# A change to a kernel

A Trainium2 kernel in raw Bass. Each change is traced through the code before it is run; then its result is given, and at the end why.

## The inputs

From the reference program:

~~~python
D_MODEL = 1024
BATCH = 1
SEQ = 128
DEPTH = 2
DEC_BATCH = 1
DEC_SEQ = 256
PAST_LEN = 128
GRID_W = 64
N_EVEN = (DEPTH + 1) // 2
N_ODD = DEPTH // 2
H_A = 4
DK_A = D_MODEL // 16
DV_A = D_MODEL // 8
GK_RANK = 16
GATE_TEMP = 16.0
H_B = 4
DK_B = D_MODEL // 16
DV_B = D_MODEL // 8
CHUNK = 64
REC_SIZES = (H_A * DK_A, H_A * DK_A, H_A * DV_A, H_A * DV_A, H_B * DK_B, H_B * DK_B, H_B * DV_B, H_B * DV_B, 2 * GK_RANK, 4 * H_B)
REC_IN = sum(REC_SIZES)
REC_OUT = H_A * DV_A + H_B * DV_B
HY_ORDER = 2
HY_EMB = 33
HY_BANDS = (HY_EMB - 1) // 2
HY_FFN = 64
HY_TARGET = 1e-2
HY_FAST_PCT = 0.3
HY_SLOW_PCT = 1.5
HY_MAX_DECAY = abs(math.log(HY_TARGET)) / HY_FAST_PCT
HY_MIN_DECAY = abs(math.log(HY_TARGET)) / HY_SLOW_PCT
N_GROUPS = 4
EXP_PER_GROUP = 4
N_EXPERTS = N_GROUPS * EXP_PER_GROUP
TOP_K = 2
D_EXPERT = D_MODEL // 2
N_MOD = 6
POS_THETA = 10000.0
EPS = 1e-6
kernel_name = 'hybrid_prefix_diffusion_gla_mlstm_hyena_hmoe'
~~~

The reference program's inputs, by name, type and shape:

~~~text
x_prompt: float32 [1, 128, 1024]
x_sample: float32 [1, 256, 1024]
state_gla: float32 [1, 1, 2, 4, 64, 128]
state_mlstm_c: float32 [1, 1, 2, 4, 64, 128]
state_mlstm_n: float32 [1, 1, 2, 4, 64]
state_mlstm_m: float32 [1, 1, 2, 4]
c: float32 [1, 1024]
c_ctx: float32 [1024]
norm1_w: float32 [2, 1024]
norm2_w: float32 [2, 1024]
norm_f_w: float32 [1024]
ada_w: float32 [2, 1024, 6144]
ada_b: float32 [2, 6144]
rec_w_in: float32 [1, 1024, 3120]
gla_gk_w: float32 [1, 2, 16, 256]
gla_gk_b: float32 [1, 2, 256]
mlstm_gate_b: float32 [1, 2, 2, 4]
gla_norm_w: float32 [1, 128]
mlstm_norm_w: float32 [1, 128]
rec_w_out: float32 [1, 1024, 1024]
hy_w_in: float32 [1, 1024, 3072]
hy_conv_w: float32 [1, 3, 3072]
hy_f_w1: float32 [1, 33, 64]
hy_f_b1: float32 [1, 64]
hy_f_freq1: float32 [1, 64]
hy_f_w2: float32 [1, 64, 64]
hy_f_b2: float32 [1, 64]
hy_f_freq2: float32 [1, 64]
hy_f_w3: float32 [1, 64, 4096]
hy_f_bias: float32 [1, 2, 1024]
hy_w_out: float32 [1, 1024, 1024]
moe_w_group: float32 [2, 1024, 4]
moe_b_group: float32 [2, 4]
moe_w_router: float32 [2, 1024, 16]
moe_b_router: float32 [2, 16]
moe_w_gate: float32 [2, 16, 1024, 512]
moe_w_up: float32 [2, 16, 1024, 512]
moe_w_down: float32 [2, 16, 512, 1024]
~~~

## The kernel

This version passes the check below. Parts that the changes do not touch are left out, as marked.

~~~python
import math
from contextlib import ExitStack
import numpy as np
import concourse.bass as bass
from concourse import mybir
F32 = mybir.dt.float32
U32 = mybir.dt.uint32
I32 = mybir.dt.int32
ALU = mybir.AluOpType
ACT = mybir.ActivationFunctionType
AX = mybir.AxisListType
P = 128
# ... lines 13 to 15 left out
T = LP + LS
# ... lines 17 to 46 left out
def tables():
# ... lines 48 to 85 left out
    return dict(t_common=common, t_rec=rec, t_hy=hy, t_emb=np.ascontiguousarray(emb), t_decay=dec, t_pos=pos)
def build(nc, A, O):
    ctx = ExitStack()
    with ctx:
# ... lines 90 to 92 left out
        def S(name):
            if name not in semaphores:
                semaphores[name] = ctx.enter_context(nc.semaphore(name))
            return semaphores[name]
# ... lines 97 to 125 left out
                self.at, self.high = 0, 0
            def get(self, n, high=False, parts=P):
                if high:
                    a, self.high = self.high, self.high + n
                    assert self.high <= 2 * SLOT, self.high
                    return ring[0:parts, 4:6, :].rearrange("p a b -> p (a b)")[:, a:a + n]
                a, self.at = self.at, self.at + n
                assert self.at <= WORK, self.at
                return work[0:parts, a:a + n]
        bank_uses = [0] * 8
        jobs = {}
        turn = [0]
        def claim(key, bank=None, keep=()):
            if bank is None:
                while turn[0] % 8 in keep:
                    turn[0] += 1
                bank = turn[0] % 8
                turn[0] += 1
            bank_uses[bank] += 1
            jobs[key] = (bank, bank_uses[bank])
            return bank
        bank_full = [S(f"bank{b}_full") for b in range(8)]
        bank_free = [S(f"bank{b}_free") for b in range(8)]
        def bank(key):
            return ps[jobs[key][0]]
        def opened(eng, key):
            b, use = jobs[key]
            if use > 1:
                eng.wait_ge(bank_free[b], use - 1)
        def full(eng, key):
            b, use = jobs[key]
            eng.wait_ge(bank_full[b], use)
        def done(ins, key):
            ins.then_inc(bank_full[jobs[key][0]], 1)
        def free(ins, key):
            ins.then_inc(bank_free[jobs[key][0]], 1)
        claim("vec", 7)
        ADA_BANK = 6
        def claim_ada(l, pair):
            claim(("adam", l, pair), ADA_BANK)
            claim(("adac", l, pair), ADA_BANK)
        for j in range(NT):
            for hf in range(2):
                claim(("x", j, hf), (2 * j + hf) % 5)
        MODS = ["rec", "moe0", "hy", "moe1"]
        UMODS = ["rec", "hy"]
        claim(("ss", "rec"), 5)
        for l in range(2):
            for pair in range(3):
                claim_ada(l, pair)
# ... lines 176 to 185 stand in the diff
            for j in range(NT):
                claim((n, j), keep=held)
        for k in range(4):
            claim(("keT", k), keep=held)
        for d in range(2):
            for j in range(NT):
                claim(("A", d, j), keep=held)
        for d in range(2):
            claim(("kv", d, 0), keep=held)
        for d in range(2):
            claim(("kv", d, 1), keep=held)
        for j in range(NT):
            claim(("oa", j), keep=held)
        claim("mtok", keep=held)
        held = (ADA_BANK, 7)
        claim("qk0", 7)
        claim("kbt", keep=held)
        for h in range(H):
            claim(("qk", h), keep=held)
            for d in range(2):
                claim(("nM", d, h), keep=held)
        for d in range(2):
            claim(("C", d))
        for j in range(NT):
            for d in range(2):
                for hp in range(2):
                    claim(("num", j, d, hp))
        claim("shw", 7)
        for j in range(NT):
            for hf in range(2):
                claim(("mixT", j, hf), 2 * j + hf)
        claim(("rt", 0), 7)
        claim(("rs", 0), 6)
        for m in range(DC):
            claim(("ro", m), m % 6)
            if m == 2:
                claim("f1", 5)
            if m == 5:
                claim("f2", 1)
        KEEP_AT = list(range(8, 14))
        def claim_moe(l):
            claim(("rtt", l), 1)
            for j in range(NT):
                for hf in range(2):
                    claim(("xt", l, j, hf), (2, 3, 4, 5, 6, 0)[2 * j + hf])
            claim(("pos", l), 7)
            for p in range(NE):
                for h in range(2):
                    claim((l, p, "X", h), 6 + h)
                if l == 1 and p - 1 in KEEP_AT:
# ... lines 236 to 299 left out
        REC_ORDER = [(0, ("qka", 3)), (3, ("qkb", 3)), (1, ("va", 2)), (4, ("vb", 2)), (2, ("ra", 2)), (5, ("ob", 2))]
# ... lines 301 to 354 left out
        qkb = a.get(4 * T).rearrange("p (m t) -> p m t", m=4)
# ... lines 356 to 358 left out
        trec = a.get(10 * P)
        mneg = [trec[:, 0:512], trec[:, 512:1024]]
        amask = [trec[:, 1024:1152].bitcast(U32), trec[:, 1152:1280].bitcast(U32)]
        wg = trec.rearrange("p (k n) -> p k n", k=DC)
# ... lines 363 to 559 left out
                    load(item)
                    for n in range(4):
                        sp.dma_start(ring[64:65, 0, n * D:(n + 1) * D], A["hy_f_bias"][0, n // 2:n // 2 + 1, :]).then_inc(S("w3_row_loaded"), 16)
                store(NE - 2)
                store(NE - 1)
                overflow_sp(l)
                for j in range(NT):
                    sp.wait_ge(S(f"token_rows_{j}"), 32 * (l + 1))
            def overflow_sp(l):
                sp.wait_ge(S("overflow_flag"), l + 1)
                over = sp.value_load(flag[0:1, 0:1], min_val=0, max_val=T + CAP - CAP2)
                with sp.If(over > CAP):
                    sp.nop().then_inc(S(f"over{l}_y_stored"), 16)
                    sp.wait_ge(S(f"over{l}_x_ready"), 1)
                    for c in range(OVF):
                        with sp.Fori(0, NE) as e:
                            n = e + NE * c
                            sp.wait_ge(S(f"over{l}_y_stored"), 16 * n + 16)
                            sp.dma_start(ug[:, 0, :], x_dram[ROWS:, :].rearrange("(e s) d -> e s d", s=P)[e + c * NE]).then_inc(S(f"over{l}_rows"), 16)
                            for kind in range(3):
                                k = 8 if kind < 2 else 4
                                sp.dma_start(ring[:, 1 + kind, :].rearrange("p (k n) -> p k n", k=k),
                                             moe_src(l, kind, e)).then_inc(S(f"over{l}_loaded"), 16)
                            sp.wait_ge(S(f"over{l}_y"), n + 1)
                            sp.dma_start(y_dram[ROWS:, :].rearrange("(e s) d -> e s d", s=P)[e + c * NE],
                                         yov).then_inc(S(f"over{l}_y_stored"), 16)
                    sp.wait_ge(S(f"over{l}_y_stored"), 16 * NE * OVF + 16)
                with sp.Else():
                    sp.nop()
                sp.nop()
            sp.dma_start(x_in[:, 0, :], A["x_prompt"][0]).then_inc(S("x_loaded"), 16)
            sp.dma_start(x_in[:, 1:3, :], A["x_sample"][0].rearrange("(j p) d -> p j d", p=P)).then_inc(S("x_loaded"), 16)
            sp.dma_start(pos_in, A["t_pos"].rearrange("(j p) d -> p j d", p=P)).then_inc(S("x_loaded"), 16)
            for item in order:
                if item[0] == "load":
                    load(item)
                else:
                    moe_loads(item[1])
            for j in range(NT):
                sp.wait_ge(S("out_rows"), j + 1)
                dst = O[0][0] if j == 0 else O[1][0, (j - 1) * P:j * P, :]
                sp.dma_start(dst, x_out[:, j, :]).then_inc(S("y_out_stored"), 16)
            sp.wait_ge(S("y_out_stored"), 16 * NT)
        @block.gpsimd
        def _(pool):
            def clear(ap, name):
                pool.memset(ap, 0.0).then_inc(S(name), 1)
            clear(wg, "wg_cleared")
            clear(zeros[:], "zeros_cleared")
            clear(gkw, "gkw_cleared")
# ... lines 610 to 616 stand in the diff
            pool.dma_start(wg[:, :, 0:32], w_in[:, :, base - 32:base]).then_inc(S("wg_loaded"), 16)
            for q in range(4):
                typ, d = q // 2, q % 2
                pool.dma_start(wg[:, :, 32 + 32 * q:36 + 32 * q],
                               w_in[:, :, base + 8 * d + 4 * typ:base + 8 * d + 4 * typ + 4]).then_inc(S("wg_loaded"), 16)
            pool.wait_ge(S("gkw_cleared"), 1)
            for d in range(2):
                pool.dma_start(gkw[16 * d:16 * d + 16, 256 * d:256 * d + 256], A["gla_gk_w"][0, d]).then_inc(S("rec_small_loaded"), 16)
            pool.wait_ge(S("mcol_cleared"), 1)
            for d in range(2):
                for typ in range(2):
                    pool.dma_start(mcol[32 * d:32 * d + 4, typ:typ + 1],
                                   A["mlstm_gate_b"][0, d, typ].rearrange("(h o) -> h o", o=1)).then_inc(S("rec_small_loaded"), 16)
                pool.dma_start(mcol[32 * d:32 * d + 4, 2:3],
                               A["state_mlstm_m"][0, 0, d].rearrange("(h o) -> h o", o=1)).then_inc(S("rec_small_loaded"), 16)
            pool.dma_start(m0b, A["state_mlstm_m"][0, 0].rearrange("d h -> (d h)").partition_broadcast(P)).then_inc(S("rec_small_loaded"), 16)
            pool.dma_start(gnw[:, 0:DV], A["gla_norm_w"][0].partition_broadcast(P)).then_inc(S("rec_small_loaded"), 16)
            pool.dma_start(gnw[:, DV:], A["mlstm_norm_w"][0].partition_broadcast(P)).then_inc(S("rec_small_loaded"), 16)
            for d in range(2):
                for kc in range(2):
# ... lines 637 to 650 stand in the diff
                pool.dma_start(x_dram[a0:a0 + p_ * n, :].rearrange("(p a) (h n) -> p (a h) n", p=p_, n=512),
                               bc(zeros[0:p_].unsqueeze(1), [p_, 2 * n, 512])).then_inc(S("x_rows_cleared"), 16)
            pool.wait_ge(S("gla_exp"), 2)
            evacuated(pool, ("qka", 3))
            for d in range(2):
                pool.tensor_tensor(ek[:, 2 * d:2 * d + 2, :], ek[:, 2 * d:2 * d + 2, :], qka[:, 2:4, :],
                                   ALU.mult).then_inc(S("ke"), 1)
            for d in range(2):
                evacuated(pool, ("kv", d, 0))
                for kc in range(2):
                    pool.dma_start(O[2][0, 0, d, 2 * kc:2 * kc + 2].rearrange("h k v -> (h k) v"), S1[:, d, kc, :]).then_inc(S("states_stored"), 16)
            pool.wait_ge(S("qin_exp"), 8)
            evacuated(pool, ("qkb", 1))
            for d in range(2):
                pool.tensor_tensor(qin[:, d, :, :], qin[:, d, :, :], qkb[:, 0:2, P:T], ALU.mult).then_inc(S("qin"), 1)
            for d in range(2):
                evacuated(pool, ("C", d))
                for kc in range(2):
                    pool.dma_start(O[3][0, 0, d, 2 * kc:2 * kc + 2].rearrange("h k v -> (h k) v"), Cout[:, d, kc * 129:kc * 129 + DV]).then_inc(S("states_stored"), 16)
                    pool.dma_start(O[4][0, 0, d, 2 * kc:2 * kc + 2].rearrange("h (k o) -> (h k) o", o=1), Cout[:, d, kc * 129 + DV:kc * 129 + DV + 1]).then_inc(S("states_stored"), 16)
                at = (LP - 1, 0)[d]
                pool.wait_ge(S("m_rows"), 1)
                pool.dma_start(O[5][0, 0, d].rearrange("(h o) -> h o", o=1), g36[32 * d:32 * d + 4, 2, at:at + 1]).then_inc(S("states_stored"), 16)
            pool.wait_ge(S("states_stored"), 16 * 14)
            full(pool, ("mixT", NT - 1, 1))
            for dst, src in (
                (embT, A["t_emb"]), (hw1, A["hy_f_w1"][0]), (hw2, A["hy_f_w2"][0]),
                (fprm[:, 0:1], A["hy_f_b1"].rearrange("o (n c) -> (o n) c", c=1)),
                (fprm[:, 1:2], A["hy_f_freq1"].rearrange("o (n c) -> (o n) c", c=1)),
                (fprm[:, 2:3], A["hy_f_b2"].rearrange("o (n c) -> (o n) c", c=1)),
                (fprm[:, 3:4], A["hy_f_freq2"].rearrange("o (n c) -> (o n) c", c=1)),
            ):
                pool.dma_start(dst, src).then_inc(S("hy_small_loaded"), 16)
            pool.dma_start(thy, A["t_hy"]).then_inc(S("dft_loaded"), 16)
            pool.dma_start(dcy, A["t_decay"].rearrange("(j p) n -> p j n", p=P)).then_inc(S("decay_loaded"), 16)
            pool.memset(h2T[64:65, :], 0.0).then_inc(S("h2_row"), 1)
            pool.wait_ge(S("h2_row"), 1)
            for a0, _ in SEQS:
                pool.memset(h2T[64:65, a0:a0 + 1], 1.0).then_inc(S("h2_row"), 1)
            def shift_rows(l):
                pool.wait_ge(S("mod_rows_stored"), 32 * (l + 1))
                pool.wait_ge(S("h2_row"), 3)
                pool.dma_start(shift_in[:, 0:2, :].rearrange("p v d -> p (v d)"),
                               shift_dram[l].rearrange("v d -> (v d)").partition_broadcast(P)).then_inc(S("mod_rows_loaded"), 16)
                pool.dma_start(shift_in[:, 2, :], A["ada_b"][l, 3 * D:4 * D].partition_broadcast(P)).then_inc(S("mod_rows_loaded"), 16)
                pool.wait_ge(S("mod_rows_loaded"), 32 * (l + 1))
                for v in range(2):
                    pool.tensor_tensor(shift_bc[:, v, :].rearrange("p (k m r) -> p m r k", k=DC, m=DC),
                                       shift_in[:, v, :].rearrange("p (m r k) -> p m r k", m=DC, k=DC),
                                       shift_in[:, 2, :].rearrange("p (m r k) -> p m r k", m=DC, k=DC), ALU.add).then_inc(S("mod_rows_ready"), 1)
# ... lines 701 to 771 left out
        def _(act):
# ... lines 773 to 779 left out
                (vrows[0:8, 0, :], A["c_ctx"].rearrange("(a b) -> a b", b=P)),
                (vrows[8:16, 0, :], A["c"].rearrange("o (a b) -> (o a) b", b=P)),
                (vrows[16:32, 0, :], A["norm1_w"].rearrange("l (a b) -> (l a) b", b=P)),
                (vrows[32:48, 0, :], A["norm2_w"].rearrange("l (a b) -> (l a) b", b=P)),
                (vrows[48:56, 0, :], A["norm_f_w"].rearrange("(a b) -> a b", b=P)),
                (vrows[56:60, 0, :], A["gla_gk_b"].rearrange("o d (a b) -> (o d a) b", b=P)),
                (vrows[0:96, 1, :], A["ada_b"].rearrange("l (a b) -> (l a) b", b=P)),
                (vrows[0:72, 2, :], A["hy_conv_w"].rearrange("o t (a b) -> (o t a) b", b=P)),
            ):
                act.dma_start(dst, src).then_inc(S("vec_rows_loaded"), 16)
            act.preload_act_table(ACT.Silu)
            def ada_rows(l, pair):
                full(act, ("adam", l, pair))
                if l or pair:
                    full(act, ("adac", l - (pair == 0), (pair - 1) % 3))
                if pair == 2 or l and pair == 0:
                    act.wait_ge(S("mod_rows_stored"), 32 * (l + (pair == 2)))
                free(act.copy(adar, bank(("adam", l, pair))[:]), ("adam", l, pair))
                if pair == 1:
                    evacuated(act, ("adam", l, pair))
                    for hf in range(2):
                        act.dma_start(shift_dram[l, :, hf * 512:(hf + 1) * 512], adar[64 + 32 * hf:66 + 32 * hf, :]).then_inc(S("mod_rows_stored"), 16)
                if l == 1 and pair == 2:
                    evacuated(act, ("adam", l, pair))
                    for hf in range(2):
                        act.dma_start(gate_dram[:, hf * 512:(hf + 1) * 512], adar[64 + 32 * hf:66 + 32 * hf, :]).then_inc(S("mod_rows_stored"), 16)
            for j in range(NT):
                full(act, ("x", j, 0))
                free(act.copy(xT[:, 0:4, j * P:(j + 1) * P], bank(("x", j, 0))[:].rearrange("p (n t) -> p n t", n=4)), ("x", j, 0))
            def square_part(name, m):
                x_ready(act, name, m)
                act.activation(squares[name][:, m, :], xT[:, m, :], ACT.Square).then_inc(S("squares"), 1)
            def square(name):
                for m in range(DC):
                    square_part(name, m)
            def root(name):
                full(act, ("ss", name))
                act.wait_ge(S("eps_set"), 1)
                free(act.activation(rstd[:], bank(("ss", name))[:, 0:T], ACT.Sqrt, bias=eps[:, 0:1], scale=1.0 / D), ("ss", name))
            def modulate(name):
                root(name)
                for m in range(DC):
                    add_shift(act, name, m)
            evacuated(act, "vec")
            act.wait_ge(S("silc_cleared"), 1)
            act.activation(silc[:, :, 0:2].rearrange("p k v -> p v k"), vecT[:, 0:2 * DC].rearrange("p (v k) -> p v k", v=2),
                           ACT.Silu).then_inc(S("silu_c"), 1)
            square("rec")
            root("rec")
            ada_rows(0, 0)
# ... lines 830 to 839 stand in the diff
                act.activation(gt[:, m, :], bank(("glog", m))[:, 0:T], ACT.Abs, bias=col(V_GKB + m)).then_inc(S("glog_abs"), 1)
            act.wait_ge(S("mlstm_f"), 1)
            act.wait_ge(S("rec_small_loaded"), 16 * REC_SMALL)
            act.activation(g36[:, 2, :], g36[:, 1, :], ACT.Abs, bias=mcol[0:36, 1:2]).then_inc(S("f_abs"), 1)
            act.wait_ge(S("glog_abs"), 4)
            chain(act.activation(gt, gt, ACT.Exp, scale=-1.0))
            act.activation(gt, gt, ACT.Ln, bias=ones[:, 0:1]).then_inc(S("gla_ln"), 1)
            act.wait_ge(S("f_abs"), 1)
            chain(act.activation(g36[:, 2, :], g36[:, 2, :], ACT.Exp, scale=-1.0))
            act.activation(g36[:, 2, :], g36[:, 2, :], ACT.Ln, bias=ones[0:36, 0:1]).then_inc(S("mlstm_ln"), 1)
            act.wait_ge(S("gla_diff"), 1)
            act.activation(eq, gt, ACT.Exp, scale=1.0 / 16).then_inc(S("gla_exp"), 1)
            act.activation(ek, gt, ACT.Exp, scale=-1.0 / 16).then_inc(S("gla_exp"), 1)
            act.activation(fexp, fcol, ACT.Exp, scale=1.0 / 16).then_inc(S("gla_fexp"), 1)
            ada_rows(1, 0)
            for j in range(NT):
                full(act, ("ra", j))
                free(act.activation(mix_tok[:, j, 0:512], bank(("ra", j))[:], ACT.Silu), ("ra", j))
            ada_rows(1, 1)
            for j in range(NT):
                full(act, ("ob", j))
                free(act.activation(mix_tok[:, j, 512:], bank(("ob", j))[:], ACT.Sigmoid), ("ob", j))
            for k in range(4):
                full(act, ("keT", k))
                free(act.copy(ke_s[:, 2 * k:2 * k + 2, :], bank(("keT", k))[:, 0:2 * P].rearrange("p (a n) -> p a n", a=2)), ("keT", k))
            act.wait_ge(S("gla_fexp"), 1)
            for d in range(2):
                full(act, ("kv", d, 0))
                for kc in range(2):
                    ins = act.activation(S1[:, d, kc, :], bank(("kv", d, 0))[:, kc * DV:(kc + 1) * DV], ACT.Copy,
                                         scale=fexp[:, 2 * d + kc, 2:3])
                free(ins, ("kv", d, 0))
            ada_rows(1, 2)
            for j in range(NT):
                full(act, ("oa", j))
                act.activation(osq[:, j, :], bank(("oa", j))[:], ACT.Square).then_inc(S("gla_squares"), 1)
            full(act, "mtok")
            act.copy(atok, bank("mtok")[:, 0:108].rearrange("p (j c) -> p j c", j=NT)).then_inc(S("atok"), 1)
            free(act.activation(emt, bank("mtok")[:, 108:216].rearrange("p (j c) -> p j c", j=NT), ACT.Exp), "mtok")
            for j in range(NT):
                full(act, ("oa", j))
            full(act, "kbt")
            free(act.copy(kbt, bank("kbt")[:, 0:2 * P].rearrange("p (a n) -> p a n", a=2)), "kbt")
            for h in range(H):
                kc, r0 = h // 2, (h % 2) * DK
                for d in range(2):
                    c = 4 * d + h
                    full(act, ("nM", d, h))
                    act.activation(qin[r0:r0 + DK, d, kc, :], bank(("nM", d, h))[r0:r0 + DK, P:T], ACT.Exp,
                                   bias=m0b[r0:r0 + DK, c:c + 1]).then_inc(S("qin_exp"), 1)
# ... lines 890 to 1020 left out
        def _(v):
# ... lines 1022 to 1030 left out
            v.tensor_tensor(x_in[:, 1:3, :], x_in[:, 1:3, :], pos_in, ALU.add).then_inc(S("x_pos"), 1)
            for j in range(NT):
                full(v, ("x", j, 1))
                free(v.tensor_copy(xT[:, 4:8, j * P:(j + 1) * P], bank(("x", j, 1))[:].rearrange("p (n t) -> p n t", n=4)), ("x", j, 1))
            full(v, "vec")
            free(v.tensor_copy(vecT[:], bank("vec")[:, 0:V_ALL]), "vec")
            def ada_cols(l, pair):
                key = ("adac", l, pair)
                at = V_ADA + l * NMOD * DC + 2 * DC * pair
                full(v, key)
                rows = bank(key)[:].rearrange("p (m q r) -> p m q r", m=4, q=4)[:, :, :, 0:2]
                bias = vecT[:, at:at + 2 * DC].rearrange("p (q m) -> p m q", m=4).unsqueeze(3)
                out = ada[:, l, 2 * DC * pair:2 * DC * (pair + 1), :].rearrange("p (q m) v -> p m q v", m=4)
                free(v.tensor_tensor(out, rows, bc(bias, [P, 4, 4, 2]), ALU.add), key)
            def gains(name):
                l, part = MODV[name]
                evacuated(v, ("adac", l, (part + 1) // 2))
                if name != "rec":
                    v.wait_ge(S("xn"), UMODS.index(name) * DC)
                    v.wait_ge(S("u_chunks"), DC)
                v.scalar_tensor_tensor(mA[:], ada[:, l, (part + 1) * DC:(part + 2) * DC, :], 1.0,
                                       bc(vecT[:, NVEC[name]:NVEC[name] + DC].unsqueeze(2), [P, DC, 2]),
                                       ALU.add, ALU.mult).then_inc(S("mA_ready"), 1)
                v.wait_ge(S("mA_ready"), UMODS.index(name) + 1)
            def modulate(name):
                s = squares[name]
                gains(name)
                evacuated(v, ("ss", name))
                chain(v.reciprocal(rstd[:], rstd[:]))
                for m in range(DC):
                    for q, (a0, a1) in enumerate(SEQS):
                        ins = v.scalar_tensor_tensor(s[:, m, a0:a1], xT[:, m, a0:a1], mA[:, m, q:q + 1], rstd[:, a0:a1],
                                                     ALU.mult, ALU.mult)
                    ins.then_inc(S("xn"), 1)
            def residual(key, m, l, part):
                full(v, key)
                for q, (a0, a1) in enumerate(SEQS):
                    ins = v.scalar_tensor_tensor(xT[:, m, a0:a1], bank(key)[:, a0:a1], mod(l, part, m, q),
                                                 xT[:, m, a0:a1], ALU.mult, ALU.add)
                free(ins, key)
            evacuated(v, ("ss", "rec"))
            chain(v.reciprocal(rstd[:], rstd[:]))
            for m in range(DC):
                v.tensor_tensor(sq[:, m, :], xT[:, m, :], rstd[:], ALU.mult).then_inc(S("xn"), 1)
            ada_cols(0, 0)
            gains("rec")
            v.wait_ge(S("xn"), DC)
            for m in range(DC):
                for q, (a0, a1) in enumerate(SEQS):
                    ins = v.tensor_scalar(uT[:, m, a0:a1], sq[:, m, a0:a1], mA[:, m, q:q + 1], mod(0, 0, m, q), ALU.mult, ALU.add)
                ins.then_inc(S("u_chunks"), 1)
# ... lines 1082 to 1090 stand in the diff
            v.tensor_copy(g36[:, 1, :], bank("mg")[64:100, 0:T]).then_inc(S("mlstm_f"), 1)
# ... lines 1092 to 1101 stand in the diff
                full(v, ("glog", m))
                v.wait_ge(S("glog_abs"), m + 1)
                free(v.tensor_scalar(B_[:, m, :], bank(("glog", m))[:, 0:T], col(V_GKB + m), 0.0, ALU.add, ALU.min), ("glog", m))
            ada_cols(0, 2)
            v.wait_ge(S("gla_ln"), 1)
            evacuated(v, ("glog", 3))
            chain(v.tensor_tensor(B_, B_, gt, ALU.subtract))
            for m in range(4):
                for a0, a1 in SEQS:
                    src, dst = B_[:, m, a0:a1], gt[:, m, a0:a1]
                    if m >= 2:
                        src, dst = src[:, ::-1], dst[:, ::-1]
                    ins = v.tensor_tensor_scan(dst, bc(ones[:, 0:1], [P, a1 - a0]), src, 0.0, ALU.mult, ALU.add)
            chain(ins)
            v.tensor_copy(refs[:, 0:2, :], gt[:, 0:2, 63::P])
            chain(v.tensor_copy(refs[:, 2:4, :], gt[:, 2:4, 64::P]))
            for d, (first, second, end) in enumerate(((1, 2, LP - 1), (2, 1, 0))):
                r = refs[:, 2 * d:2 * d + 2, :]
                fc = fcol[:, 2 * d:2 * d + 2, :]
                v.tensor_copy(fc[:, :, 0:1], r[:, :, first:first + 1])
                v.tensor_tensor(fc[:, :, 1:2], r[:, :, second:second + 1], r[:, :, first:first + 1], ALU.subtract)
                ins = v.tensor_tensor(fc[:, :, 2:3], gt[:, 2 * d:2 * d + 2, end:end + 1], r[:, :, 0:1], ALU.subtract)
            chain(ins)
            v.tensor_tensor(gt.rearrange("p m (j t) -> p (m j) t", j=NT), gt.rearrange("p m (j t) -> p (m j) t", j=NT),
                            bc(refs.rearrange("p m j -> p (m j)").unsqueeze(2), [P, 4 * NT, P]),
                            ALU.subtract).then_inc(S("gla_diff"), 1)
            for j in range(NT):
                full(v, ("va", j))
                free(v.tensor_copy(va[:, j, :], bank(("va", j))[:]), ("va", j))
            for j in range(NT):
                full(v, ("vb", j))
                free(v.tensor_copy(vb[:, j, :, 0:DV], bank(("vb", j))[:].rearrange("p (h n) -> p h n", h=H)), ("vb", j))
            ada_cols(1, 0)
            v.wait_ge(S("mlstm_ln"), 1)
            chain(v.tensor_scalar(g36[:, 1, :], g36[:, 1, :], mcol[0:36, 1:2], 0.0, ALU.add, ALU.min))
            chain(v.tensor_tensor(g36[:, 1, :], g36[:, 1, :], g36[:, 2, :], ALU.subtract))
            def scans(src, dst, op, init):
                for d in range(2):
                    for q, (a0, a1) in enumerate(SEQS):
                        r = slice(32 * d, 32 * d + 4)
                        s_, d_ = g36[r, src, a0:a1], g36[r, dst, a0:a1]
                        if d:
                            s_, d_ = s_[:, ::-1], d_[:, ::-1]
                        ins = v.tensor_tensor_scan(d_, bc(ones[r, 0:1], [4, a1 - a0]), s_, init(r, q), ALU.mult, op)
                chain(ins)
            scans(1, 3, ALU.add, lambda r, q: 0.0)
            chain(v.tensor_tensor(g36[:, 4, :], g36[:, 0, :], g36[:, 3, :], ALU.subtract))
            scans(4, 5, ALU.max, lambda r, q: 0.0 if q == 0 else mcol[r, 2:3])
            chain(v.tensor_scalar(g36[:, 5, :], g36[:, 5, :], -1.0, None, ALU.mult))
            v.tensor_tensor(g36[:, 2, :], g36[:, 3, :], g36[:, 5, :], ALU.subtract)
# ... lines 1152 to 1161 left out
            ada_cols(1, 1)
            v.wait_ge(S("A_cleared"), 1)
            v.wait_ge(S("rec_tables_loaded"), 16)
# ... lines 1165 to 1182 left out
            ada_cols(1, 2)
# ... lines 1184 to 1566 left out
        def _(pe):
# ... lines 1568 to 1584 left out
            def ada_mm(l, j):
                key, two = ("adam", l, j // 4), j % 4
                w = loaded(pe, ("ada", l, j)).rearrange("p (k n) -> p k n", k=2)
                if two == 0:
                    opened(pe, key)
                for k in range(2):
                    for q in range(4):
                        ins = pe.matmul(bank(key)[32 * q:32 * q + 32, :], silc[:, 2 * two + k, :], w[:, k, q * 512:(q + 1) * 512],
                                        start=(two == 0 and k == 0), stop=(two == 3 and k == 1))
                if two == 3:
                    done(ins, key)
                else:
                    ins.then_inc(S("ada_halves"), 1)
            def ada_tr(l, pair):
                evacuated(pe, ("adam", l, pair))
                transposes(("adac", l, pair), [(m * P, adar[:, m * P:(m + 1) * P]) for m in range(4)])
# ... lines 1601 to 1606 left out
                ins = pe.matmul(bank(key)[:, 0:T], ones[:], squares[name][:, m, :], start=(m == 0), stop=(m == DC - 1))
                if m == DC - 1:
                    done(ins, key)
            def sumsq(name):
                for m in range(DC):
                    sumsq_part(name, m)
            def route_part(l, m):
                key, sums = ("rt", l), ("rs", l)
                if m == 0:
                    opened(pe, key)
                    opened(pe, sums)
                    pe.wait_ge(S("ones_set"), 1)
                    pe.wait_ge(S("route_weights"), l + 1)
                evacuated(pe, (("ro", "ho")[l], m))
                for j in range(NT):
                    ins = pe.matmul(bank(key)[32 * j:32 * j + 32, 0:P], wrm[:, min(j, 1), m, :], xT[:, m, j * P:(j + 1) * P],
                                    start=(m == 0), stop=(m == DC - 1))
                if m == DC - 1:
                    done(ins, key)
                pe.wait_ge(S("squares"), (1 + 2 * l) * DC + m + 1)
                for j in range(NT):
                    ins = pe.matmul(bank(sums)[32 * j:32 * j + 32, 0:P], ones[:, 0:32], msq[:, m, j * P:(j + 1) * P],
                                    start=(m == 0), stop=(m == DC - 1))
                if m == DC - 1:
                    done(ins, sums)
            def all_u(name):
                for m in range(DC):
                    u_ready(pe, name, m)
            def wide(key, w, rows=P, fresh=None):
                opened(pe, key)
                for k in range(DC):
                    if fresh is not None:
                        u_ready(pe, fresh, k)
                    ins = pe.matmul(bank(key)[0:rows, 0:T], w(k), uT[:, k, :], start=(k == 0), stop=(k == DC - 1))
                done(ins, key)
            pe.wait_ge(S("x_loaded"), 48)
            for j in range(NT):
                if j == 1:
                    pe.wait_ge(S("x_pos"), 1)
                for hf in range(2):
                    transposes(("x", j, hf), [(n * P, x_in[:, j, (4 * hf + n) * P:(4 * hf + n + 1) * P]) for n in range(4)])
            pe.wait_ge(S("vec_rows_loaded"), 16 * 8)
            transposes("vec", [(0, vrows[0:60, 0, :]), (V_ADA, vrows[0:96, 1, :]), (V_CONV, vrows[0:72, 2, :])])
            pe.wait_ge(S("silu_c"), 1)
            ada_mm(0, 0)
            sumsq("rec")
            for j in range(1, 4):
                ada_mm(0, j)
            ada_tr(0, 0)
            w = loaded(pe, ("rec", 0)).rearrange("p (k n) -> p k n", k=DC)
# ... lines 1657 to 1673 stand in the diff
                opened(pe, ("glog", m))
                done(pe.matmul(bank(("glog", m))[:, 0:T], gkw[:, m * P:(m + 1) * P], gkT, start=True, stop=True), ("glog", m))
            ada_mm(0, 11)
            for name, jb in (("va", 1), ("vb", 4), ("ra", 2), ("ob", 5)):
                w = loaded(pe, ("rec", jb)).rearrange("p (k n) -> p k n", k=DC)
                for j in range(NT):
                    key = (name, j)
                    opened(pe, key)
                    done(accumulate(key, bank(key)[:], [(uT[:, k, j * P:(j + 1) * P], w[:, k, :]) for k in range(DC)]), key)
                    n = 3 * ("va", "vb", "ra", "ob").index(name) + j
                    if n == 0:
                        ada_tr(0, 2)
                    elif n in (5, 10):
                        ada_tr(1, n // 5 - 1)
                    else:
                        ada_mm(1, n - 1 - (n > 5) - (n > 10))
            def head(h):
                return h // 2, (h % 2) * DK
            pe.wait_ge(S("ke"), 2)
            for k in range(4):
                d = k // 2
                j = (0, 1 + d)[k % 2]
                transposes(("keT", k), [(kc * P, ek[:, 2 * d + kc, j * P:(j + 1) * P]) for kc in range(2)])
            ada_mm(1, 9)
            ada_mm(1, 10)
            pe.wait_ge(S("qe"), 2)
            for d in range(2):
                for j in range(NT):
                    key = ("A", d, j)
                    opened(pe, key)
                    t = slice(j * P, (j + 1) * P)
                    for h in (0, 2, 1, 3):
                        kc, r0 = head(h)
                        if h == 1:
                            settle(ins)
                        ins = pe.matmul(bank(key)[:, h * P:(h + 1) * P], ek[r0:r0 + DK, 2 * d + kc, t],
                                        eq[r0:r0 + DK, 2 * d + kc, t], start=True, stop=True)
                    done(ins, key)
            ada_mm(1, 11)
            for w_ in range(2):
                for d in range(2):
                    key = ("kv", d, w_)
                    k = 2 * d + w_
                    j = (0, (1, 2)[d])[w_]
                    evacuated(pe, ("keT", k))
                    evacuated(pe, ("va", j))
                    opened(pe, key)
                    for h in range(H):
                        kc, r0 = head(h)
                        ins = pe.matmul(bank(key)[r0:r0 + DK, kc * DV:(kc + 1) * DV], ke_s[:, 2 * k + kc, r0:r0 + DK],
# ... lines 1724 to 1748 left out
            ada_tr(1, 2)
            for m in range(4):
                evacuated(pe, ("qkb", m))
            opened(pe, "qk0")
            for h in (0, 2, 1, 3):
# ... lines 1754 to 1756 left out
                ins = pe.matmul(bank("qk0")[:, h * P:(h + 1) * P], qkb[r0:r0 + DK, 2 + kc, 0:P], qkb[r0:r0 + DK, kc, 0:P], start=True, stop=True)
            done(ins, "qk0")
            transposes("kbt", [(kc * P, qkb[:, 2 + kc, 0:P]) for kc in range(2)])
            for h in range(H):
                kc, r0 = head(h)
                opened(pe, ("qk", h))
                for s in range(2):
                    ins = pe.matmul(bank(("qk", h))[:, s * LS:(s + 1) * LS], qkb[r0:r0 + DK, 2 + kc, (s + 1) * P:(s + 2) * P],
                                    qkb[r0:r0 + DK, kc, P:T], start=True, stop=True)
# ... lines 1766 to 1815 left out
            for jb in range(2):
                w = loaded(pe, ("ro", jb)).rearrange("p (k n) -> p k n", k=DC)
                for mm in range(4):
                    m = 4 * jb + mm
                    wide(("ro", m), lambda k: w[:, k, mm * P:(mm + 1) * P])
# ... lines 1821 to 2028 left out
            for m in range(3 * DC):
                if m % 4 == 0:
                    w = loaded(pe, ("hin", m // 4)).rearrange("p (k n) -> p k n", k=DC)
                wide(("z", m), lambda k: w[:, k, (m % 4) * P:(m % 4 + 1) * P], fresh="hy" if m == 0 else None)
# ... lines 2033 to 2107 left out
    arrays, A = {}, {}
# ... lines 2109 to 2111 left out
        A[name] = nc.dram_tensor(f"in_{name}", a.shape, mybir.dt.from_np(a.dtype), kind="ExternalInput").ap()
# ... lines 2113 to 2116 left out
~~~

## The check

Each version is built for the chip and then run in the instruction-level simulator with its race detector on. The run must end, and the outputs must be finite and agree with the reference within bounds. A version can fail by a data race, a semaphore race, a deadlock, NaN or inf, wrong values, a read of memory that it has not written, or a refusal by the build. The simulator fills memory that was never written with NaN and refuses most reads of bytes that still belong to an earlier tile.

## Change 1, to the kernel above

~~~diff
--- before.py
+++ after.py
@@ -176,10 +176,10 @@
         held = (ADA_BANK,)
         for m in range(4):
             claim(("qka", m), keep=held)
+        for m in range(4):
+            claim(("qkb", m), keep=held)
         claim("gk", keep=held)
         claim("mg", keep=held)
-        for m in range(4):
-            claim(("qkb", m), keep=held)
         for m in range(4):
             claim(("glog", m), keep=held)
         for n in ("va", "vb", "ra", "ob"):
@@ -610,7 +610,7 @@
             clear(g36, "g36_cleared")
             clear(mcol, "mcol_cleared")
             pool.memset(vb[:, :, :, DV:DV + 1], 1.0).then_inc(S("vb_ones"), 1)
-            pool.wait_ge(S("slot3_loaded"), 16)
+            pool.wait_ge(S("slot2_loaded"), 32)
             pool.wait_ge(S("wg_cleared"), 1)
             w_in = A["rec_w_in"][0].rearrange("(k p) n -> p k n", p=P)
             base = w_in.shape[2] - 16
@@ -637,14 +637,13 @@
                     pool.dma_start(S0[:, d, kc, :], A["state_gla"][0, 0, d, 2 * kc:2 * kc + 2].rearrange("h k v -> (h k) v")).then_inc(S("rec_small_loaded"), 16)
                     pool.dma_start(C0[:, d, kc, 0:DV], A["state_mlstm_c"][0, 0, d, 2 * kc:2 * kc + 2].rearrange("h k v -> (h k) v")).then_inc(S("rec_small_loaded"), 16)
                     pool.dma_start(C0[:, d, kc, DV:], A["state_mlstm_n"][0, 0, d, 2 * kc:2 * kc + 2].rearrange("h (k o) -> (h k) o", o=1)).then_inc(S("rec_small_loaded"), 16)
+            full(pool, "mg")
+            pool.dma_start(trec, A["t_rec"]).then_inc(S("rec_tables_loaded"), 16)
             for l in range(2):
                 pool.dma_start(wr[:, :, l, 0:NG], A["moe_w_group"][l].rearrange("(k p) n -> p k n", p=P)).then_inc(S("router_loaded"), 16)
                 pool.dma_start(wr[:, :, l, NG:], A["moe_w_router"][l].rearrange("(k p) n -> p k n", p=P)).then_inc(S("router_loaded"), 16)
                 pool.dma_start(b20[:, l, 0:NG], A["moe_b_group"][l].partition_broadcast(P)).then_inc(S("router_loaded"), 16)
                 pool.dma_start(b20[:, l, NG:], A["moe_b_router"][l].partition_broadcast(P)).then_inc(S("router_loaded"), 16)
-            full(pool, "mg")
-            pool.dma_start(trec, A["t_rec"]).then_inc(S("rec_tables_loaded"), 16)
-            full(pool, ("qkb", 3))
             clear(A_sb, "A_cleared")
             pool.wait_ge(S("zeros_cleared"), 1)
             for a0, p_, n in ((0, P, ROWS // P), (ROWS // P * P, ROWS % P, 1)):
@@ -830,10 +829,10 @@
             for m in range(2):
                 full(act, ("qka", m))
                 free(act.activation(qka[:, m, :], bank(("qka", m))[:, 0:T], ACT.Copy, scale=DK ** -0.5), ("qka", m))
-            ada_rows(0, 1)
             for m in range(2):
                 full(act, ("qkb", m))
                 free(act.activation(qkb[:, m, :], bank(("qkb", m))[:, 0:T], ACT.Copy, scale=DK ** -0.5), ("qkb", m))
+            ada_rows(0, 1)
             ada_rows(0, 2)
             for m in range(4):
                 full(act, ("glog", m))
@@ -1082,9 +1081,13 @@
             for m in range(2, 4):
                 full(v, ("qka", m))
                 free(v.tensor_copy(qka[:, m, :], bank(("qka", m))[:, 0:T]), ("qka", m))
+            for m in range(2, 4):
+                full(v, ("qkb", m))
+                free(v.tensor_copy(qkb[:, m, :], bank(("qkb", m))[:, 0:T]), ("qkb", m))
             full(v, "gk")
             v.wait_ge(S("gkw_cleared"), 1)
             free(v.tensor_copy(gkT, bank("gk")[0:32, 0:T]), "gk")
+            ada_cols(0, 1)
             full(v, "mg")
             v.wait_ge(S("g36_cleared"), 1)
             v.tensor_copy(g36[:, 0, :], bank("mg")[0:36, 0:T])
@@ -1092,10 +1095,6 @@
             v.wait_ge(S("mlstm_f"), 1)
             v.wait_ge(S("rec_small_loaded"), 16 * REC_SMALL)
             free(v.tensor_scalar(g36[:, 0, :], g36[:, 0, :], mcol[0:36, 0:1], None, ALU.add), "mg")
-            ada_cols(0, 1)
-            for m in range(2, 4):
-                full(v, ("qkb", m))
-                free(v.tensor_copy(qkb[:, m, :], bank(("qkb", m))[:, 0:T]), ("qkb", m))
             for m in range(DC):
                 u_ready(v, "rec", m)
             for m in range(4):
@@ -1657,17 +1656,18 @@
             for m in range(4):
                 wide(("qka", m), lambda k: w[:, k, m * P:(m + 1) * P], fresh="rec" if m == 0 else None)
             ada_mm(0, 4)
-            pe.wait_ge(S("wg_loaded"), 16 * 5)
-            wide("gk", lambda k: wg[:, k, 0:32], 32)
-            ada_mm(0, 5)
-            wide("mg", lambda k: wg[:, k, 32:160])
-            ada_mm(0, 6)
             w = loaded(pe, ("rec", 3)).rearrange("p (k n) -> p k n", k=DC)
             for m in range(4):
                 wide(("qkb", m), lambda k: w[:, k, m * P:(m + 1) * P])
-                ada_mm(0, 7 + m)
-                if m == 0:
-                    ada_tr(0, 1)
+                if m < 3:
+                    ada_mm(0, 5 + m)
+            pe.wait_ge(S("wg_loaded"), 16 * 5)
+            wide("gk", lambda k: wg[:, k, 0:32], 32)
+            ada_tr(0, 1)
+            ada_mm(0, 8)
+            ada_mm(0, 9)
+            wide("mg", lambda k: wg[:, k, 32:160])
+            ada_mm(0, 10)
             evacuated(pe, "gk")
             pe.wait_ge(S("rec_small_loaded"), 16 * REC_SMALL)
             for m in range(4):
~~~

### Trace

1. Hunks in order.
 - Claims: `("qkb", m)` now precedes `"gk"` and `"mg"`; PSUM banks and use numbers change.
 - Pool gate before the `wg` loads: `slot3_loaded` 16 becomes `slot2_loaded` 32.
 - Pool: `full(pool, "mg")` and the `trec` DMA move ahead of the router loads; `full(pool, ("qkb", 3))` before `clear(A_sb, ...)` is removed.
 - Act: `ada_rows(0, 1)` moves behind the `qkb` 0 and 1 evacuations (`adar`, bank 6).
 - Vector: `qkb` 2 and 3 move before `gk`; `ada_cols(0, 1)` moves between `gk` and `mg`.
 - PE: `qkb` moves before `gk`/`mg`; `ada_mm(0, 5..10)` and `ada_tr(0, 1)` are interleaved anew.

2. Banks. `turn` starts at 0 and bank 6 is skipped. New: `qka` 0,1,2,3; `qkb` 4,5,7,0; `gk` 1; `mg` 2; `glog` 3,4,5,7. Old: `gk` 4, `mg` 5, `qkb` 7,0,1,2, `glog` 3,4,5,7. The total is the same, so `va` starts at bank 0 both times. Earlier uses: bank 0 has x(0,0) and x(2,1); banks 1 to 4 one x each; bank 5 `ss`; bank 7 `vec`. Hence `qka0` is use 3 of bank 0 and `qkb3` use 4; `gk` is use 3 of bank 1, `mg` use 3 of bank 2, `qkb0..2` use 2 of banks 4, 5, 7, and `glog0..3` use 3 of 3, 4, 5, 7. PE now issues `qka`, `qkb`, `gk`, `mg`, `glog`, the claim order in every bank, so `bank_full` counts name the right use.

3. Does any `opened` wait for an evacuation stuck behind it? `qkb0..2` wait for x(2,0), `ss` and `vec`, all freed before `u_chunks` can be complete. `qkb3` waits `bank_free[0] >= 3`, act's `qka0` copy, whose only wait is `full` of `qka0`. `gk` waits on act's `qka1`; `mg` on Vector's `qka2`. `glog0` waits on `qka3`, `glog1` and `glog2` on act's `qkb0` and `qkb1`, `glog3` on Vector's `qkb2`. Act evacuates `qkb0` and `qkb1` before `ada_rows(0, 1)`, so none of these depends on `ada_rows(0, 1)`. No cycle here.

4. Bank 6 is the sharper place: uses run adam(0,0), adac(0,0), adam(0,1), adac(0,1), adam(0,2). PE: `ada_mm(0, 4)`, `qkb0`, 5, `qkb1`, 6, `qkb2`, 7, `qkb3`, `gk`, `ada_tr(0, 1)`, 8, 9, `mg`, 10.
 - `ada_mm(0, 4)` opens adam(0,1) after `ada_cols(0, 0)` frees adac(0,0); that precedes `u_chunks` on Vector.
 - `ada_mm(0, 7)` has `two == 3` and marks adam(0,1) full. Act, past `qkb1`, runs `ada_rows(0, 1)`; its wait on adac(0,0) is long met.
 - `ada_tr(0, 1)` waits for that copy, then fills adac(0,1).
 - `ada_mm(0, 8)` has `two == 0` and waits for adac(0,1) to be freed by `ada_cols(0, 1)`.
 Question: is Vector stopped before that by `full(v, "mg")`, since `mg` follows `ada_mm(0, 8)` on PE? The moved line `ada_cols(0, 1)` stands before `full(v, "mg")`. Ahead of it Vector waits only for `qka2`, `qka3`, `qkb2`, `qkb3`, `gk` and `gkw_cleared`; the four products and `gk` are earlier on PE, and pool clears `gkw` at its start. The cycle does not form.

5. After `mg`: Vector waits `rec_small_loaded`, whose DMAs pool issues before its new `full(pool, "mg")`. PE waits `evacuated(pe, "gk")` and the same loads, runs `glog0..3`, then `ada_mm(0, 11)`. Act sits in `ada_rows(0, 2)` until adam(0,2) is full, before its `glog` reads; the four `glog` products open on evacuations done earlier (step 3), so PE reaches 11. `ada_rows(0, 2)` also needs `mod_rows_stored` at 32, the two DMAs act issued in `ada_rows(0, 1)`. `va0` opens on `qkb3`'s evacuation, `va1` on `gk`'s, `va2` on `mg`'s; all are on Vector before its `glog` loop.

6. Pool gate. Can `slot2_loaded >= 32` wait on something only pool supplies? The load routine and `order` are left out. On a rotation of R slots, slot 2's second load is item R+2 and needs the release of item 2, one of `ada(0, 0..3)` if loads follow use. PE finishes those before `rec 0`, and their printed needs include `silu_c`, `squares` and the x and vec loads. Pool's clears of `wg`, `zeros`, `gkw`, `g36` and `mcol` stand ahead of the gate. The first PE need for `wg` is `wg_loaded` 80 at `gk`. On the printed lines the gate opens in time. The bytes of `wg` are guarded by `wg_cleared`, kept on the next line, so the slot semaphore was not protecting that memory against pool's own clear.

7. Ring order: PE now consumes `rec 3` after `ada(0, 4)`, while the load list is not in the diff. Suppose the list follows the old use: ada0..3, rec0, ada4, ada5, ada6, rec3 (item 8). With four slots, item 8 needs item 4 (`rec0`) released, its release key being `("qka", 3)`; PE has done that. Items 6 and 7 need only ada2 and ada3. So `rec 3` arrives while ada5 and ada6 sit unread, and no cycle forms. `("qkb", 3)` is the release key of `rec 3` and its use number is recomputed from the claims. The `ada_mm` order is unchanged, so counts on `ada_halves` mean the same item. The exact list is unseen.

8. `trec` over `wg`: the DMA overwrites what `gk` and `mg` read. `full(pool, "mg")` still precedes it. The Trainium skill's TensorE page says matmuls start and complete in program order, so `mg` full also covers `gk`. All five `wg` DMAs landed before that, since PE waited for 80. Router loads are issued later, but nothing on the printed path to `mg` waits for `router_loaded`.

9. Removed `full(pool, ("qkb", 3))` before the `A_sb` memset. Where `A_sb` lies is left out; what did the wait imply? Old: completion of `qka`, `gk`, `mg`, `qkb`, `ada_mm` up to (0,9) and `ada_tr(0, 1)`, plus the evacuations of `qka0..2`. New: `mg` is last of the four groups and follows `ada_tr(0, 1)` and `ada_mm(0, 9)`; its predecessors `qkb3`, `gk`, `mg` opened on `qka0`, `qka1`, `qka2`. The retained `full(pool, "mg")` therefore implies the same PE history, and it stands before `clear(A_sb, ...)`. Closed.

10. Data. `qkb` in SBUF is written sooner, but only after PE has consumed every `u_chunks`, hence after x and vec staging was read. Act writes rows 0 and 1, Vector 2 and 3, as in the old split. The matmul start flags, scales and shapes are unchanged. In the `qkb` loop `w` is not disturbed by `ada_mm`, whose `w` is local. `g36` keeps its `g36_cleared` and `mlstm_f` waits.

11. Weighing: no fault follows from the printed lines. The riskiest new ordering is `ada_mm(0, 8)` ahead of `mg`, closed by `ada_cols(0, 1)` standing before `full(v, "mg")`; the riskiest new access is the `A_sb` memset without its own wait, closed by `full(pool, "mg")`. What remains open is the unseen load list against the new gate and the earlier `rec 3`, where a fault would be a hang. The forecast is that the version passes.

Verdict before the run: it passes the check (chance of passing: 86 in 100).

### Result

The version passed the check. It also gave the right result on a Trainium2 chip.

## Why change 1 passed

A near version deadlocked:

~~~text
DeadlockException: Deadlock detected!
simulate(): machine quiescent with 40 timeline(s) still parked — deadlock:
  Core 0: ACT waits for PE, PE waits for ACT.
  The program has branches, so an instruction said to be still to come may never run.
  Core 0: ACT is stuck at I-1838 (EventSemaphore, just before kernel.py:796): bank6_full (Sem106) is 4 and must be >= 5. PE I-5140 (Matmult, kernel.py:1591) would add 1, but comes 44 i
~~~

From that version to this one:

~~~diff
--- before.py
+++ after.py
@@ -638,4 +638,6 @@
                     pool.dma_start(C0[:, d, kc, 0:DV], A["state_mlstm_c"][0, 0, d, 2 * kc:2 * kc + 2].rearrange("h k v -> (h k) v")).then_inc(S("rec_small_loaded"), 16)
                     pool.dma_start(C0[:, d, kc, DV:], A["state_mlstm_n"][0, 0, d, 2 * kc:2 * kc + 2].rearrange("h (k o) -> (h k) o", o=1)).then_inc(S("rec_small_loaded"), 16)
+            full(pool, "mg")
+            pool.dma_start(trec, A["t_rec"]).then_inc(S("rec_tables_loaded"), 16)
             for l in range(2):
                 pool.dma_start(wr[:, :, l, 0:NG], A["moe_w_group"][l].rearrange("(k p) n -> p k n", p=P)).then_inc(S("router_loaded"), 16)
@@ -643,6 +645,4 @@
                 pool.dma_start(b20[:, l, 0:NG], A["moe_b_group"][l].partition_broadcast(P)).then_inc(S("router_loaded"), 16)
                 pool.dma_start(b20[:, l, NG:], A["moe_b_router"][l].partition_broadcast(P)).then_inc(S("router_loaded"), 16)
-            full(pool, "mg")
-            pool.dma_start(trec, A["t_rec"]).then_inc(S("rec_tables_loaded"), 16)
             clear(A_sb, "A_cleared")
             pool.wait_ge(S("zeros_cleared"), 1)
@@ -1088,4 +1088,5 @@
             v.wait_ge(S("gkw_cleared"), 1)
             free(v.tensor_copy(gkT, bank("gk")[0:32, 0:T]), "gk")
+            ada_cols(0, 1)
             full(v, "mg")
             v.wait_ge(S("g36_cleared"), 1)
@@ -1095,5 +1096,4 @@
             v.wait_ge(S("rec_small_loaded"), 16 * REC_SMALL)
             free(v.tensor_scalar(g36[:, 0, :], g36[:, 0, :], mcol[0:36, 0:1], None, ALU.add), "mg")
-            ada_cols(0, 1)
             for m in range(DC):
                 u_ready(v, "rec", m)
~~~

The tight place is bank 6, shared by `("adam", l, pair)` and `("adac", l, pair)`. Its fifth use is `("adam", 0, 2)`. `ada_mm(0, 8)` has `two == 0`, so `opened` makes PE wait for four frees. The fourth is `ada_cols(0, 1)` on Vector.

The new PE order puts `ada_mm(0, 8)` ahead of `wide("mg", ...)`. Vector must therefore reach `ada_cols(0, 1)` without waiting for `mg`. The line standing before `full(v, "mg")` ensures this: the earlier waits, on `qka`, `qkb` and `gk`, are all fed before `ada_mm(0, 8)`.

The near version kept `ada_cols(0, 1)` after `mg`'s evacuation. PE would then wait for Vector's free, while Vector waited at `full(v, "mg")` for a product behind PE's own wait.

The message fits. `bank6_full` is 4, so `ada_tr(0, 1)` had finished, and ACT in `ada_rows(0, 2)` needs 5, which the end of `adam(0, 2)` gives. It names ACT and PE, not Vector. ACT's own blocked copy would also increment `bank6_free`, for which PE waits in `ada_mm(0, 8)`. From that wait to the end of `adam(0, 2)` PE has 32 `ada_mm` products, 8 of `mg` and 4 of `glog` to issue, which matches the 44 in the message.

The rule comes from the code: a bank's next use opens only after its previous one is freed, and each engine meets its waits in order. The older kernel had `ada_cols(0, 1)` after `mg` too, but there PE issued `mg` before `ada_mm(0, 8)`.

The trace in hindsight. The forecast was right. Step 4 decided it: it found the wait of `ada_mm(0, 8)` on `ada_cols(0, 1)`, asked whether `full(v, "mg")` stood in between, and closed that with the moved line. The near version's run shows that cycle's effect. Recounted banks agree: `qkb` 4, 5, 7, 0; `gk` 1; `mg` 2; `glog` 3, 4, 5, 7. Step 9's list is short. In the old order `ada_mm(0, 8)` stood ahead of `qkb3` and waited for `ada_cols(0, 1)`, which followed `mg`'s evacuation on Vector, so the removed wait also implied that evacuation; `full(pool, "mg")` does not.

Step 7 supposed a load list and four slots. Step 6 reasoned on a general slot rotation. Both rest on left-out lines; the pass settles, for this program, that the new `slot2_loaded` gate and the earlier `rec 3` do not hang. Step 9's closing of the `A_sb` memset is consistent with the race detector's silence in the simulator; the reported chip run gave the right result.

To carry over. When a matmul product is moved behind another job on PE's queue, check that the engine freeing that job's PSUM bank does so before it waits for the moved product.
